# A change to a kernel

A Trainium2 kernel in Tile for eight cores. Each change is traced through the code before it is run; then its result is given, and at the end why.

## The inputs

From the reference program:

~~~python
D_MODEL = 1024
BATCH = 1
SEQ = 512
DEPTH = 1
H_A = 8
DQK_A = D_MODEL // 16
DV_A = D_MODEL // 8
QK_A = H_A * DQK_A
V_A = H_A * DV_A
CHUNK = 64
CONV_K = 4
H_B = 8
HD_B = D_MODEL // 8
W_B = H_B * HD_B
QBLK = 128
D_FF = 4 * D_MODEL
EPS = 1e-6
IN_SIZES = (QK_A, QK_A, V_A, V_A, H_A, H_A, W_B, W_B, W_B, D_MODEL, D_MODEL)
IN_COLS = sum(IN_SIZES)
kernel_name = "hybrid_mlstm_stickbreaking_block"
_drawn_inputs = setup_float32
def setup_float32(seed: int = 0) -> dict:
    key = jax.random.key(0)
    ks = jax.random.split(key, 15)
    n = jax.random.normal
    f32 = jnp.float32
    x = n(ks[0], (BATCH, SEQ, D_MODEL), f32)
    norm_mix_g = 1.0 + 0.1 * n(ks[1], (DEPTH, D_MODEL), f32)
    w_in = n(ks[2], (DEPTH, D_MODEL, IN_COLS), f32) * D_MODEL ** -0.5
    b_if = jnp.concatenate([0.5 * n(ks[3], (DEPTH, H_A), f32),
                            3.0 + 0.5 * n(ks[4], (DEPTH, H_A), f32)], axis=-1)
    b_gate = 0.02 * n(ks[5], (DEPTH, 2 * D_MODEL), f32)
    conv_w = n(ks[6], (DEPTH, CONV_K, 2 * QK_A), f32) * CONV_K ** -0.5
    mlstm_norm_g = 1.0 + 0.1 * n(ks[7], (DEPTH, V_A), f32)
    sb_q_norm_g = 1.0 + 0.1 * n(ks[8], (DEPTH, HD_B), f32)
    sb_k_norm_g = 1.0 + 0.1 * n(ks[9], (DEPTH, HD_B), f32)
    w_out = n(ks[10], (DEPTH, D_MODEL, D_MODEL), f32) * D_MODEL ** -0.5
    norm_mlp_g = 1.0 + 0.1 * n(ks[11], (DEPTH, D_MODEL), f32)
    w_up = n(ks[12], (DEPTH, D_MODEL, D_FF), f32) * D_MODEL ** -0.5
    w_down = n(ks[13], (DEPTH, D_FF, D_MODEL), f32) * D_FF ** -0.5
    return {"x": x, "norm_mix_g": norm_mix_g, "w_in": w_in, "b_if": b_if, "b_gate": b_gate,
            "conv_w": conv_w, "mlstm_norm_g": mlstm_norm_g, "sb_q_norm_g": sb_q_norm_g,
            "sb_k_norm_g": sb_k_norm_g, "w_out": w_out, "norm_mlp_g": norm_mlp_g,
            "w_up": w_up, "w_down": w_down}
def setup_float32(seed=0):
    import zlib
    import numpy as np
    out = dict(_drawn_inputs(seed))
    spreads = {}
    factors = {'b_gate': 8.0, 'sb_q_norm_g': 3.372, 'sb_k_norm_g': 3.151}
    for name, (base, spread) in spreads.items():
        noise = np.random.default_rng([zlib.crc32(name.encode()), seed]).standard_normal(out[name].shape)
        drawn = base * np.exp(spread * noise) if base else spread * noise
        out[name] = __import__('jax').numpy.asarray(drawn.astype(out[name].dtype))
    for name, factor in factors.items():
        out[name] = (out[name] * factor).astype(out[name].dtype)
    return out
def setup_inputs():
    return {k: jnp.asarray(v).astype(jnp.bfloat16) for k, v in setup_float32(0).items()}
~~~

## The kernel

This version passes the check below.

~~~python
import math
from contextlib import ExitStack
from concourse import bass, mybir
from concourse.replica_groups import get_hbm_peer
BF = mybir.dt.bfloat16
F32 = mybir.dt.float32
AF = mybir.ActivationFunctionType
OP = mybir.AluOpType
GROUPS = [list(range(8))]
ET = mybir.EngineType
AX = ("core_a", "core_b", "hbm")
EPS = 1e-6
BIG = 1.0e30
def input_shard_spec():
    return {
        "mlstm_norm_g": (None, AX),
        "w_up": (None, None, "hbm"),
    }
def bc(ap, shape):
    return ap.to_broadcast(shape)
def kernel(tc, ins, outs):
    nc = tc.nc
    PE, ACT, DVE, GP, SP = nc.tensor, nc.scalar, nc.vector, nc.gpsimd, nc.sync
    x_d = ins["x"][0]
    w_in = ins["w_in"][0].rearrange("(k p) c -> p k c", p=128)
    out = outs[0][0]
    pid = SP.partition_id()
    gpid = GP.partition_id()
    with (
        tc.sbuf_pool(name="sb", bufs=1) as sb,
        tc.psum_pool(name="ps", bufs=1) as psp,
        ExitStack() as stack,
    ):
        def S(shape, dt, name, tag=None):
            return sb.tile(shape, dt, name=name, tag=tag or name)
        def P(shape, name, b):
            return psp.tile(shape, F32, name=name, tag="b%d" % b, bufs=1)
        x_sb = S([128, 4, 1024], BF, "x_sb")
        wtok = S([128, 8, 514], BF, "wtok")
        def wload(dst, off):
            SP.dma_start(out=dst, in_=w_in[:, :, bass.ds(pid * 128 + off, 128)])
        for i in range(4):
            SP.dma_start(out=x_sb[:, i, :], in_=x_d[i * 128:(i + 1) * 128, :])
        wload(wtok[:, :, 256:384], 3088)
        vrow1 = S([8, 128], BF, "vrow1")
        ACT.dma_start(out=vrow1[:], in_=ins["norm_mix_g"][0].rearrange("(k p) -> k p", p=128))
        vrowA = S([2, 128], BF, "vrowA")
        vrowB = S([1, 128], BF, "vrowB")
        vrowC = S([6, 128], BF, "vrowC")
        bif = S([128, 2], BF, "bif")
        SP.dma_start(out=vrowA[0:1, :], in_=ins["sb_q_norm_g"][:, :])
        SP.dma_start(out=vrowA[1:2, :], in_=ins["sb_k_norm_g"][:, :])
        wfe = S([128, 8, 512], BF, "wfe")
        w16 = S([128, 8, 16], BF, "w16")
        SP.dma_start(out=vrowB[:], in_=ins["mlstm_norm_g"][:, :])
        SP.dma_start(out=w16[:], in_=w_in[:, :, 3072:3088])
        wload(wtok[:, :, 384:512], 4112)
        SP.dma_start(out=wfe[:, :, 0:64], in_=w_in[:, :, bass.ds(pid * 64, 64)])
        SP.dma_start(out=wfe[:, :, 64:128], in_=w_in[:, :, bass.ds(pid * 64 + 512, 64)])
        wload(wtok[:, :, 0:128], 1024)
        wload(wtok[:, :, 128:256], 5136)
        wload(wfe[:, :, 128:256], 2048)
        wload(wfe[:, :, 256:384], 6160)
        wload(wfe[:, :, 384:512], 7184)
        half = nc.s_assert_within(pid & 1, 0, 1)
        other = nc.s_assert_within((pid + 1) & 1, 0, 1)
        vrowD = S([4, 128], BF, "vrowD")
        gm_v = ins["norm_mlp_g"][0].rearrange("(c s k p) -> c s k p", c=2, s=2, p=128)
        for c in range(2):
            SP.dma_start(out=vrowD[2 * c:2 * c + 2, :], in_=gm_v[c, bass.ds(half, 1)].rearrange("s k p -> (s k) p"))
        wout = S([128, 8, 512], BF, "wout")
        wo_v = ins["w_out"][0].rearrange("(k p) c -> p k c", p=128)
        for c in range(2):
            SP.dma_start(out=wout[:, :, c * 256:c * 256 + 256], in_=wo_v[:, :, bass.ds(half * 256 + c * 512, 256)])
        wup = S([128, 8, 2048], BF, "wup")
        wu_v = ins["w_up"][0].rearrange("(c s k p) n -> p c s k n", c=2, s=2, p=128)
        wdn = S([128, 2, 32, 256], BF, "wdn")
        wd_v = ins["w_down"][0].rearrange("(s k p) c -> p s k c", s=2, p=128)
        def load_up(side, k, a, b):
            src = wu_v[:, k // 2, bass.ds((half, other)[side], 1), k % 2, a:b]
            SP.dma_start(out=wup[:, side * 4 + k, a:b], in_=src.rearrange("p s n -> p (s n)"))
        def load_down(c, side, a, n):
            src = wd_v[:, bass.ds((half, other)[side], 1), a:a + n, bass.ds(half * 256 + c * 512, 256)]
            SP.dma_start(out=wdn[:, c, side * 16 + a:side * 16 + a + n], in_=src.rearrange("p s k c -> p (s k) c"))
        for k in range(4):
            load_up(0, k, 0, 2048)
        for k in range(2):
            load_up(1, k, 0, 2048)
        load_up(1, 2, 0, 1024)
        man = tc.manual_schedule(engines={ET.PE, ET.Activation, ET.DVE, ET.Pool, ET.SP})
        stack.enter_context(man)
        ones_b = S([128, 128], BF, "ones_b")
        DVE.memset(ones_b[:], 1.0)
        negh = S([128, 8], F32, "negh")
        DVE.memset(negh[:], -0.5)
        warm = S([128, 512], BF, "warm")
        DVE.memset(warm[:], 0.0)
        zer = S([128, 512], F32, "zer")
        DVE.memset(zer[:], 0.0)
        negones = S([128, 128], BF, "negones")
        DVE.memset(negones[:], -1.0)
        vaug = S([128, 4, 129], BF, "vaug")
        DVE.memset(vaug[:, :, 128:129], 1.0)
        qkp = S([128, 515], BF, "qkp")
        DVE.memset(qkp[:, 0:3], 0.0)
        ident = S([128, 128], BF, "ident")
        GP.affine_select(out=ident[:], in_=ones_b[:], pattern=[[-1, 128]], compare_op=OP.is_equal, fill=0.0, base=0, channel_multiplier=1)
        GP.dma_start(out=bif[:], in_=ins["b_if"][:, :].rearrange("o (t h) -> o t h", t=2)[:, :, bass.ds(gpid, 1)].rearrange("o t h -> o (t h)").to_broadcast([128, 2]))
        GP.dma_start(out=vrowC[2:6, 0:64], in_=ins["conv_w"][0][:, bass.ds(gpid * 64, 64)])
        GP.dma_start(out=vrowC[2:6, 64:128], in_=ins["conv_w"][0][:, bass.ds(gpid * 64 + 512, 64)])
        GP.dma_start(out=vrowC[0:2, :], in_=ins["b_gate"][0].rearrange("(t c) -> t c", t=2)[:, bass.ds(gpid * 128, 128)])
        yrecv = S([128, 2, 8, 64], BF, "yrecv")
        junk = S([128, 1024], BF, "junk")
        junk2 = S([128, 128], BF, "junk2")
        ACT.activation(out=junk2[:, 0:8], in_=negh[:], func=AF.Softplus)
        def warmup(n, b, cols=512):
            wp = P([128, 512], "warm_ps", b)
            for _ in range(n):
                PE.matmul(wp[:, 0:cols], lhsT=warm[:, 0:128], rhs=warm[:, 0:cols], start=True, stop=True)
        warmup(4, 5)
        vp1 = P([128, 8], "vp1", 5)
        PE.matmul(vp1[:], lhsT=vrow1[:], rhs=ident[0:8, 0:8], start=True, stop=True)
        vc1 = S([128, 8], F32, "vc1")
        hT = S([128, 8, 512], BF, "hT")
        ss = S([128, 4], F32, "ss")
        rx = S([128, 4], F32, "rx")
        vb = S([128, 4, 128], BF, "vb")
        qkn = S([128, 4, 2, 128], BF, "qkn")
        gts = S([128, 4, 2], F32, "gts")
        ssq = S([128, 2, 4], F32, "ssq")
        rq = S([128, 2, 4], F32, "rq")
        qkT = S([128, 2, 512], BF, "qkT")
        gqk = S([128, 2], F32, "gqk")
        vc = S([128, 24], F32, "vc")
        tmx = S([128, 4], F32, "tmx")
        epst = S([128, 4], F32, "epst")
        rxb16 = S([128, 4], BF, "rxb16")
        rxb = S([128, 512], BF, "rxb")
        hN = S([128, 8, 512], BF, "hN")
        u_b = S([128, 128], BF, "u_b")
        ident_f = S([128, 128], F32, "ident_f")
        neg_l = S([128, 128], BF, "neg_l")
        mbig = S([128, 128], F32, "mbig")
        x_own = S([128, 512], BF, "x_own")
        pqs = [P([128, 258], "pq", 2 + i) for i in range(4)]
        tps = {}
        def sumsq(i):
            ACT.activation(out=junk[:], in_=x_sb[:, i, :], func=AF.Square, scale=1.0 / 32, accum_out=ss[:, i:i + 1])
            GP.tensor_scalar(tmx[:, i:i + 1], ss[:, i:i + 1], EPS, None, op0=OP.add)
            GP.tensor_tensor(rx[:, i:i + 1], tmx[:, i:i + 1], negh[:, 0:1], op=OP.pow)
        def xtrans(i):
            for hf in range(2):
                tp = P([128, 4, 128], "tp", hf + 6 * (i % 2))
                tps[i, hf] = tp
                for kk in range(4):
                    k = hf * 4 + kk
                    PE.matmul(tp[:, kk, :], lhsT=x_sb[:, i, k * 128:(k + 1) * 128], rhs=ident[:], start=True, stop=True)
        def xevac(i, hf):
            tp = tps[i, hf]
            dst = hT[:, hf * 4:hf * 4 + 4, i * 128:(i + 1) * 128]
            if (i, hf) == (3, 1):
                for kk in range(4):
                    ACT.activation(out=hT[:, 4 + kk, i * 128:(i + 1) * 128], in_=tp[:, kk, :], func=AF.Copy, scale=vc1[:, 4 + kk:5 + kk])
            else:
                DVE.tensor_tensor(dst, tp[:], bc(vc1[:, hf * 4:hf * 4 + 4].unsqueeze(2), [128, 4, 128]), op=OP.mult)
        def proj(i, t):
            ts = slice(i * 128, (i + 1) * 128)
            sl = slice(0, 128) if t == 0 else slice(128, 258)
            for k in range(8):
                PE.matmul(pqs[i][:, sl], lhsT=hT[:, k, ts], rhs=wtok[:, k, 256 + sl.start:256 + sl.stop], start=(k == 0 and t == 0), stop=(k == 7), skip_group_check=True)
            ACT.activation(out=junk2[:], in_=pqs[i][:, t * 128:(t + 1) * 128], func=AF.Square, scale=128.0 ** -0.5, accum_out=ssq[:, t, i:i + 1])
        def qkpow(t, a, b):
            GP.tensor_tensor(rq[:, t, a:b], ssq[:, t, a:b], epst[:, a:b], op=OP.add)
            GP.tensor_tensor(rq[:, t, a:b], rq[:, t, a:b], negh[:, a:b], op=OP.pow)
        def qkscale(i):
            DVE.tensor_tensor(qkn[:, i, :, :], pqs[i][:, 0:256].rearrange("p (a b) -> p a b", a=2), bc(rq[:, :, i:i + 1], [128, 2, 128]), op=OP.mult)
        def qktrans(i2, b):
            q = P([128, 2, 2, 128], "qkT_ps", b)
            for i in range(2):
                for t in range(2):
                    PE.matmul(q[:, t, i, :], lhsT=qkn[:, 2 * i2 + i, t, :], rhs=ident[:], start=True, stop=True)
            DVE.tensor_tensor(qkT[:, :, i2 * 256:(i2 + 1) * 256], q[:].rearrange("p t i b -> p t (i b)"), bc(gqk[:].unsqueeze(2), [128, 2, 256]), op=OP.mult)
        for i in range(4):
            sumsq(i)
        DVE.tensor_copy(vc1[:], vp1[:])
        for i in range(4):
            xtrans(i)
            xevac(i, 0)
            xevac(i, 1)
        proj(0, 0)
        proj(1, 0)
        for t in range(2):
            GP.tensor_copy(wtok[:, :, 512 + t:513 + t], w16[:, :, bass.ds(gpid + 8 * t, 1)])
        GP.affine_select(out=u_b[:], in_=ones_b[:], pattern=[[1, 128]], compare_op=OP.is_ge, fill=0.0, base=0, channel_multiplier=-1)
        proj(2, 0)
        proj(3, 0)
        DVE.tensor_copy(rxb16[:], rx[:])
        DVE.tensor_scalar(epst[:], tmx[:], EPS, None, op0=OP.mult)
        rxp = P([128, 512], "rxp", 1)
        for i in range(4):
            PE.matmul(rxp[:, i * 128:(i + 1) * 128], lhsT=bc(rxb16[:, i:i + 1], [128, 128]), rhs=ident[:], start=True, stop=True)
        ACT.activation(out=rxb[:], in_=rxp[:], func=AF.Copy)
        vps = P([128, 32], "vps", 0)
        PE.matmul(vps[:, 0:2], lhsT=vrowA[:], rhs=ident[0:2, 0:2], start=True, stop=True, skip_group_check=True)
        PE.matmul(vps[:, 2:8], lhsT=vrowC[:], rhs=ident[0:6, 0:6], start=False, stop=True, skip_group_check=True)
        PE.matmul(vps[:, 20:21], lhsT=vrowB[:], rhs=ident[0:1, 0:1], start=False, stop=True, skip_group_check=True)
        DVE.tensor_copy(gqk[:, 0:1], vps[:, 0:1])
        DVE.tensor_scalar(gqk[:, 1:2], vps[:, 1:2], 128.0 ** -0.5, None, op0=OP.mult)
        DVE.tensor_copy(vc[:, 9:15], vps[:, 2:8])
        DVE.tensor_copy(vc[:, 4:5], vps[:, 20:21])
        DVE.tensor_copy(ident_f[:], ident[:])
        def norm_h(a, b):
            for k in range(a, b):
                DVE.tensor_tensor(hN[:, k, :], hT[:, k, :], rxb[:], op=OP.mult)
        norm_h(0, 2)
        GP.affine_select(out=neg_l[:], in_=negones[:], pattern=[[-1, 128]], compare_op=OP.is_ge, fill=0.0, base=0, channel_multiplier=1)
        GP.affine_select(out=mbig[:], in_=zer[:, 0:128], pattern=[[1, 128]], compare_op=OP.is_ge, fill=BIG, base=0, channel_multiplier=-1)
        qkpow(0, 0, 4)
        GP.tensor_tensor(hN[:, 7, :], hT[:, 7, :], rxb[:], op=OP.mult)
        hbias = S([128, 2], F32, "hbias")
        DVE.tensor_scalar(hbias[:], vc[:, 9:11], 0.5, None, op0=OP.mult)
        spf = S([128, 9], F32, "spf")
        sph = S([128, 2, 2, 4], BF, "sph")
        DVE.memset(spf[:, 0:1], 0.0)
        def gate_pre(i):
            DVE.scalar_tensor_tensor(gts[:, i, :], in0=pqs[i][:, 256:258], scalar=rx[:, i:i + 1], in1=bif[:], op0=OP.mult, op1=OP.add)
        for i in range(4):
            proj(i, 1)
            if i % 2 == 1:
                qkpow(1, i - 1, i + 1)
        gate_pre(0)
        norm_h(2, 4)
        gate_pre(1)
        norm_h(4, 6)
        gate_pre(2)
        gate_pre(3)
        ACT.activation(out=spf[:, 1:5], in_=gts[:, :, 1], func=AF.Softplus, scale=-1.0)
        norm_h(6, 7)
        DVE.tensor_tensor_scan(spf[:, 5:9], spf[:, 0:4], zer[:, 0:4], 0.0, op0=OP.add, op1=OP.add)
        spc = spf[:, 1:9].rearrange("p (a b) -> p a b", a=2)
        qkscale(0)
        qkscale(1)
        DVE.tensor_copy(sph[:, :, 0], spc)
        DVE.tensor_tensor(sph[:, :, 1], spc, sph[:, :, 0], op=OP.subtract)
        qkscale(2)
        qkscale(3)
        pqk = P([128, 512], "pqk", 6)
        for k in range(8):
            PE.matmul(pqk[:], lhsT=wfe[:, k, 0:128], rhs=hN[:, k, :], start=(k == 0), stop=(k == 7))
        ACT.activation(out=qkp[:, 3:515], in_=pqk[:], func=AF.Copy)
        cacc = S([128, 512], F32, "cacc")
        cp = [cacc] + [S([128, 512], F32, "cp%d" % j) for j in range(1, 4)]
        for j in range(4):
            ACT.activation(out=cp[j][:], in_=qkp[:, j:j + 512], func=AF.Copy, scale=vc[:, 11 + j:12 + j])
        GP.tensor_tensor(cp[0][:], cp[0][:], cp[1][:], op=OP.add)
        pvs = {}
        def vproj(i, ks=range(8)):
            if i % 2 == 0 and ks[0] == 0:
                pvs[i // 2] = P([128, 2, 256], "pv", 7 - i // 2)
            pv = pvs[i // 2]
            for k in ks:
                PE.matmul(pv[:, i % 2, :], lhsT=hN[:, k, i * 128:(i + 1) * 128], rhs=wtok[:, k, 0:256], start=(k == 0), stop=(k == 7))
        def vevac(i2):
            pv = pvs[i2]
            DVE.tensor_copy(vaug[:, 2 * i2:2 * i2 + 2, 0:128], pv[:, :, 0:128])
            if i2 == 0:
                vbevac(0)
        def vbevac(i2):
            DVE.tensor_scalar(vb[:, 2 * i2:2 * i2 + 2, :], pvs[i2][:, :, 128:256], 0.5, None, op0=OP.mult)
        vproj(0, range(4))
        qktrans(0, 0)
        vproj(0, range(4, 8))
        qktrans(1, 4)
        pBt = P([128, 512], "pBt", 6)
        pB = pBt[:, 0:8]
        for h in range(2):
            PE.matmul(pB, lhsT=(u_b, ones_b)[h][:], rhs=sph[:, h].rearrange("p a b -> p (a b)"), start=(h == 0), stop=(h == 1), skip_group_check=True)
        pb = S([128, 4], F32, "pb")
        cc_ = S([128, 4], F32, "c_s")
        c16 = S([128, 4], BF, "c16")
        c32 = S([128, 4], F32, "c32")
        DVE.tensor_reduce(out=pb[:], in_=pB.rearrange("p (a b) -> p b a", a=2), op=OP.add, axis=mybir.AxisListType.X)
        DVE.tensor_tensor(cc_[:], gts[:, :, 0], pb[:], op=OP.add)
        DVE.tensor_copy(c16[:], cc_[:])
        DVE.tensor_scalar(c32[:], cc_[:], -math.log(32.0), None, op0=OP.add)
        vproj(1)
        OFF = [0, 512, 1024, 896]
        Z = [P([128, 512], "z0", 1), P([128, 512], "z1", 2), P([128, 512], "z2", 3)]
        zv = [Z[0][:, 0:512], Z[1][:, 0:384], Z[2][:, 0:256], Z[1][:, 384:512]]
        sp = S([128, 1280], BF, "sp")
        at = S([128, 1280], BF, "at")
        wt = S([128, 1280], BF, "wt")
        pt = S([128, 1280], BF, "pt")
        def blk(t, j, a=0, n=None):
            return t[:, OFF[j] + a:OFF[j] + (512 - 128 * j if n is None else a + n)]
        for j in (0, 1, 3, 2):
            PE.matmul(zv[j], lhsT=qkT[:, 1, j * 128:(j + 1) * 128], rhs=qkT[:, 0, j * 128:512], start=(j != 3), stop=False, skip_group_check=True)
        pcb = P([128, 512], "pcb", 5)
        for j in range(4):
            PE.matmul(pcb[:, j * 128:(j + 1) * 128], lhsT=bc(c16[:, j:j + 1], [128, 128]), rhs=ident[:], start=True, stop=True)
        vevac(0)
        DVE.tensor_tensor(cp[2][:], cp[2][:], cp[3][:], op=OP.add)
        DVE.tensor_tensor(cp[0][:], cp[0][:], cp[2][:], op=OP.add)
        mb = S([128, 512], F32, "mb")
        DVE.tensor_tensor_scan(mb[:], pcb[:], zer[:], 0.0, op0=OP.max, op1=OP.max)
        mdg = S([128, 4, 128], F32, "mdg")
        for a, b, z in ((0, 512, Z[0][:]), (512, 1024, Z[1][:]), (1024, 1280, Z[2][:, 0:256])):
            ACT.activation(out=sp[:, a:b], in_=z, func=AF.Softplus)
        h2r = S([128, 4, 128], BF, "h2r")
        uR = S([128, 2050], BF, "uR")
        NP = 2
        CW = 512 // NP
        grecv = [S([128, 8, CW], BF, "gr%d" % c) for c in range(NP)]
        cc = stack.enter_context(tc.collective(replica_groups=GROUPS, shared_outs=[yrecv[:], h2r[:], uR[:]] + [g[:] for g in grecv], sems=10))
        def causal(t):
            for j in (0, 1, 3, 2):
                GP.affine_select(out=blk(t, j, 0, 128), in_=blk(t, j, 0, 128), pattern=[[1, 128]], compare_op=OP.is_gt, fill=0.0, base=0, channel_multiplier=-1)
        causal(sp)
        GP.tensor_tensor(mdg[:], mb[:].rearrange("p (a b) -> p a b", a=4), bc(mbig[:].unsqueeze(1), [128, 4, 128]), op=OP.add)
        th2 = S([128, 512], BF, "th2")
        ACT.activation(out=th2[:], in_=cacc[:], func=AF.Tanh, scale=0.5)
        vproj(2)
        for j in range(4):
            n = 512 - 128 * j
            PE.matmul(zv[j], lhsT=neg_l[:], rhs=blk(sp, j), start=False, stop=(j == 3), skip_group_check=True)
            for j2 in range(j + 1, 4):
                PE.matmul(zv[j][:, (j2 - j) * 128:n], lhsT=negones[:], rhs=blk(sp, j2), start=False, stop=(j2 == 3), skip_group_check=True)
        qk2 = S([64, 2, 512], BF, "qk2")
        for t, a, b in ((0, 0, 512), (1, 0, 128), (1, 128, 512)):
            DVE.scalar_tensor_tensor(qk2[:, t, a:b], in0=th2[64 * t:64 * t + 64, a:b], scalar=1.0, in1=cacc[64 * t:64 * t + 64, a:b], op0=OP.add, op1=OP.mult)
        em = S([128, 4], F32, "em")
        mdx = S([128, 4, 128], F32, "mdx")
        GP.tensor_tensor(mdx[:], mb[:].rearrange("p (a b) -> p a b", a=4), bc(ident_f[:].unsqueeze(1), [128, 4, 128]), op=OP.mult)
        xu = nc.s_assert_within(gpid * 2 - (gpid & 1), 0, 13)
        for c in range(2):
            GP.tensor_copy(x_own[:, c * 256:c * 256 + 256], x_sb[:].rearrange("p i (u f) -> p (i u) f", f=256)[:, bass.ds(xu + 2 * c, 1), :].rearrange("p a b -> p (a b)"))
        for j in range(3):
            ACT.activation(out=blk(wt, j, 128, 384 - 128 * j), in_=mb[:, (j + 1) * 128:512], func=AF.Exp, scale=-1.0, bias=c32[:, j:j + 1])
        for j in (0, 1, 3, 2):
            ACT.activation(out=blk(wt, j, 0, 128), in_=mdg[:, j, :], func=AF.Exp, scale=-1.0, bias=c32[:, j:j + 1])
        for a, b, z in ((0, 512, Z[0][:]), (512, 1024, Z[1][:]), (1024, 1280, Z[2][:, 0:256])):
            ACT.activation(out=at[:, a:b], in_=z, func=AF.Exp)
        causal(at)
        vproj(3)
        vevac(1)
        def gate(t, b, lo=0, hi=512):
            pt_ = P([128, hi - lo], "pgate", b)
            qs = slice(lo, hi)
            for k in range(8):
                PE.matmul(pt_[:], lhsT=wfe[:, k, 128 * (t + 1):128 * (t + 2)], rhs=hN[:, k, qs], start=(k == 0), stop=(k == 7))
            ACT.activation(out=tg[:, t, qs], in_=pt_[:], func=AF.Tanh, scale=0.5, bias=hbias[:, t - 1:t])
        g0 = P([128, 512], "g0", 7)
        def gate0(ks):
            for k in ks:
                PE.matmul(g0[:], lhsT=wfe[:, k, 128:256], rhs=hN[:, k, :], start=(k == 0), stop=(k == 7))
        gate0(range(1))
        tg = S([128, 3, 512], BF, "tg")
        s_ps = [P([128, 512], "s0", 0), P([128, 512], "s1", 4), P([128, 512], "s2", 5)]
        sv = [s_ps[0][:, 0:512], s_ps[1][:, 0:384], s_ps[2][:, 0:256], s_ps[1][:, 384:512]]
        for j in (0, 1, 3, 2):
            PE.matmul(sv[j], lhsT=qk2[:, 1, j * 128:(j + 1) * 128], rhs=qk2[:, 0, j * 128:512], start=True, stop=True, skip_group_check=True)
        for a, b, z in ((0, 512, s_ps[0][:]), (512, 1024, s_ps[1][:]), (1024, 1280, s_ps[2][:, 0:256])):
            DVE.tensor_tensor(pt[:, a:b], z, wt[:, a:b], op=OP.mult)
        vbevac(1)
        g4 = S([128, 1], F32, "g4")
        DVE.tensor_scalar(g4[:], vc[:, 4:5], 0.25, None, op0=OP.mult)
        DVE.tensor_reduce(out=em[:], in_=mdx[:], op=OP.add, axis=mybir.AxisListType.X)
        GP.tensor_tensor(em[:], pb[:], em[:], op=OP.subtract)
        gate0(range(1, 8))
        ACT.activation(out=tg[:, 0, :], in_=g0[:], func=AF.Tanh, scale=0.5)
        ACT.activation(out=em[:], in_=em[:], func=AF.Exp)
        numb = S([128, 4, 128], BF, "numb")
        ssn = S([128, 4], F32, "ssn")
        dd = S([128, 4], F32, "dd")
        d2 = S([128, 4], F32, "d2")
        rn = S([128, 4], F32, "rn")
        dgn = S([128, 4, 128], BF, "dgn")
        npss = []
        for i2 in range(2):
            nps = P([128, 2, 256], "nps", (6, 0)[i2])
            npss.append(nps)
            for ii in range(2):
                i = i2 * 2 + ii
                for j in range(i + 1):
                    PE.matmul(nps[:, ii, 0:129], lhsT=blk(pt, j, (i - j) * 128, 128), rhs=vaug[:, j, :], start=(j == 0), stop=(j == i))
            DVE.tensor_copy(numb[:, 2 * i2:2 * i2 + 2, :], nps[:, :, 0:128])
            for ii in range(2):
                i = i2 * 2 + ii
                ACT.activation(out=junk2[:], in_=numb[:, i, :], func=AF.Square, scale=128.0 ** -0.5, accum_out=ssn[:, i:i + 1])
            den = nps[:, :, 128:129].rearrange("p a b -> p (a b)")
            sl = slice(2 * i2, 2 * i2 + 2)
            DVE.tensor_tensor(dd[:, sl], den, em[:, sl], op=OP.max)
            DVE.scalar_tensor_tensor(dd[:, sl], in0=den, scalar=-1.0, in1=dd[:, sl], op0=OP.mult, op1=OP.max)
            DVE.scalar_tensor_tensor(d2[:, sl], in0=dd[:, sl], scalar=EPS, in1=dd[:, sl], op0=OP.mult, op1=OP.mult)
            GP.tensor_tensor(rn[:, sl], ssn[:, sl], d2[:, sl], op=OP.add)
            GP.tensor_tensor(rn[:, sl], rn[:, sl], negh[:, 0:2], op=OP.pow)
        gate(1, 4)
        gto = S([128, 512], BF, "gto")
        DVE.tensor_scalar(gto[:], tg[:, 0, :], 1.0, g4[:], op0=OP.add, op1=OP.mult)
        for i in range(4):
            DVE.tensor_scalar(dgn[:, i, :], ident[:], rn[:, i:i + 1], None, op0=OP.mult)
        ga = S([128, 512], BF, "ga")
        DVE.scalar_tensor_tensor(ga[:], in0=tg[:, 1, :], scalar=1.0, in1=gto[:], op0=OP.add, op1=OP.mult)
        yb_ps = P([128, 512], "yb_ps", 1)
        for j in range(4):
            PE.matmul(yb_ps[:, j * 128:512], lhsT=vb[:, j, :], rhs=blk(at, j), start=(j == 0), stop=(j == 3), skip_group_check=True)
        def halves(ap):
            return ap.rearrange("p (g q t) -> p q g t", g=4, q=2)
        def gate2(q, b):
            pt_ = P([128, 4, 64], "pgate", b)
            for k in range(8):
                PE.matmul(pt_[:], lhsT=wfe[:, k, 384:512], rhs=halves(hN[:, k, :])[:, q], start=(k == 0), stop=(k == 7))
            ACT.activation(out=tg2[:, q], in_=pt_[:], func=AF.Tanh, scale=0.5, bias=hbias[:, 1:2])
        tg2 = S([128, 2, 4, 64], BF, "tg2")
        gate2(0, 5)
        ya_ps = P([128, 512], "ya_ps", 2)
        for i in range(4):
            PE.matmul(ya_ps[:, i * 128:(i + 1) * 128], lhsT=numb[:, i, :], rhs=dgn[:, i, :], start=True, stop=True)
        t1 = S([128, 2, 4, 64], BF, "t1")
        t2 = S([128, 2, 4, 64], BF, "t2")
        yah = S([128, 4, 64], BF, "yah")
        ysend = S([128, 2, 8, 64], BF, "ysend")
        for q in range(2):
            if q == 0:
                DVE.tensor_tensor(t1[:, 0], halves(ya_ps[:])[:, 0], halves(ga[:])[:, 0], op=OP.mult)
                ACT.activation(out=yah[:], in_=halves(ya_ps[:])[:, 1], func=AF.Copy)
                GP.tensor_tensor(t1[:, 1], yah[:], halves(ga[:])[:, 1], op=OP.mult)
                gate2(1, 3)
            DVE.scalar_tensor_tensor(t2[:, q], in0=tg2[:, q], scalar=1.0, in1=halves(yb_ps[:])[:, q], op0=OP.add, op1=OP.mult)
            k, a = ((6, 1024), (7, 0))[q]
            DVE.tensor_copy(wup[0:1, k, a:a + 1], t1[0:1, q, 0, 0:1])
            load_up(1, k - 4, a, 2048)
            DVE.tensor_tensor(ysend[:, q].rearrange("p (g h) t -> p g h t", h=2), bc(t1[:, q].unsqueeze(2), [128, 4, 2, 64]), bc(t2[:, q].unsqueeze(2), [128, 4, 2, 64]), op=OP.add)
            inc = cc.remote_dma_broadcast_einops(yrecv[:, q], ysend[:, q], remote_sem=cc.sems[q], rearrange="R p S f -> S p R f")
            cc.wait_inc(cc.sems[q], inc, acquire=[yrecv[:, q]])
        load_down(0, 0, 0, 8)
        load_down(0, 0, 8, 8)
        h2 = S([128, 4, 128], BF, "h2")
        x2b = S([128, 4, 128], BF, "x2b")
        x2s = S([128, 4, 128], BF, "x2s")
        uS = S([128, 2050], BF, "uS")
        sqf = S([128, 4], F32, "sqf")
        r2 = S([128, 1], F32, "r2")
        x2h = S([128, 512], F32, "x2h")
        gsend = [S([128, CW], BF, "gs%d" % c) for c in range(NP)]
        outv = out.rearrange("(g p) (c n) -> p g c n", p=128, c=2)
        xps = [P([128, 2, 128], "x2ps", 6), P([128, 2, 128], "x2ps", 7)]
        for m in range(4):
            PE.matmul(xps[m // 2][:, m % 2, :], lhsT=x_own[:, m * 128:(m + 1) * 128], rhs=ident[:], start=(m % 2 == 0), stop=False, skip_group_check=True)
        gps = P([128, 4], "gps", 0)
        PE.matmul(gps[:], lhsT=vrowD[:], rhs=ident[0:4, 0:4], start=True, stop=True)
        ACT.activation(out=vc[:, 0:4], in_=gps[:], func=AF.Copy)
        warmup(4, 4)
        def pair(dst, src, sem):
            for arm in tc.SwitchCoreId([ET.Pool], n=128):
                p = get_hbm_peer(arm.pa)
                cc.remote_dma(dst, src, remote_sem=sem, pid=p.peer_pid, routing_id=p.peer_routing_id, dma_engine_mask=p.peer_dma_mask)
            cc.wait_inc(sem, 16, acquire=[dst])
        for q in range(2):
            for m in range(4):
                for rr in range(8):
                    PE.matmul(xps[m // 2][:, m % 2, q * 64:(q + 1) * 64], lhsT=wout[:, rr, m * 128:(m + 1) * 128], rhs=yrecv[:, q, rr, :], start=False, stop=(rr == 7 and q == 1), skip_group_check=True)
        for m2 in range(2):
            xp = xps[m2]
            ms = slice(2 * m2, 2 * m2 + 2)
            for m in (2 * m2, 2 * m2 + 1):
                DVE.tensor_scalar(h2[:, m, :], xp[:, m - 2 * m2, :], vc[:, m:m + 1], None, op0=OP.mult)
            ACT.activation(out=x2s[:, ms, :], in_=xp[:], func=AF.Square)
            ACT.activation(out=x2b[:, ms, :], in_=xp[:], func=AF.Copy)
        pair(h2r[:], h2[:], cc.sems[2])
        DVE.tensor_copy(wdn[0:1, 0, 16, 0:1], h2[0:1, 0, 0:1])
        load_down(0, 1, 0, 8)
        load_down(0, 1, 8, 8)
        load_down(1, 0, 0, 8)
        load_down(1, 0, 8, 8)
        ups = [P([128, 4, 128], "up", b) for b in (4, 0, 1, 2)]
        def up_part(f4, ks, src, k0):
            for ff in range(4):
                f = f4 * 4 + ff
                for k in ks:
                    PE.matmul(ups[f4][:, ff, :], lhsT=wup[:, k, f * 128:(f + 1) * 128], rhs=src[:, k - k0, :], start=(k == 0 and ff == 0), stop=(k == 7), skip_group_check=True)
        for k in range(4):
            up_part(0, (k,), h2, 0)
        for f4 in range(1, 4):
            up_part(f4, (0, 1, 2, 3), h2, 0)
        sq = P([128, 1], "sq", 5)
        for k in range(4):
            PE.matmul(sq[:], lhsT=x2s[:, k, :], rhs=ones_b[:, 0:1], start=(k == 0), stop=(k == 3))
        DVE.tensor_copy(sqf[:, 0:1], sq[:])
        DVE.tensor_copy(uS[:, 2048:2049], sqf[:, 0:1])
        DVE.tensor_tensor(uS[:, 2049:2050], sqf[:, 0:1], uS[:, 2048:2049], op=OP.subtract)
        xt = P([128, 4, 128], "xt", 3)
        for mm in range(4):
            PE.matmul(xt[:, mm, :], lhsT=x2b[:, mm, :], rhs=ident[:], start=True, stop=True)
        ACT.activation(out=x2h[:], in_=xt[:].rearrange("p a b -> p (a b)"), func=AF.Copy)
        for f4 in range(4):
            up_part(f4, (4, 5, 6, 7), h2r, 4)
            rl = sb.tile([128, 512], F32, name="rl", tag="rl", bufs=2)
            ACT.activation(out=rl[:], in_=ups[f4][:].rearrange("p a b -> p (a b)"), func=AF.Relu)
            DVE.tensor_tensor(uS[:, f4 * 512:(f4 + 1) * 512], rl[:], rl[:], op=OP.mult)
            if f4 % 2 == 1:
                us = slice(f4 * 512 - 512, 2050 if f4 == 3 else 1024)
                pair(uR[:, us], uS[:, us], cc.sems[3 + f4 // 2])
                if f4 == 1:
                    DVE.tensor_copy(wdn[0:1, 1, 16, 0:1], uS[0:1, 1023:1024])
                    load_down(1, 1, 0, 4)
                else:
                    DVE.tensor_copy(wdn[0:1, 1, 20, 0:1], uS[0:1, 2047:2048])
                    load_down(1, 1, 4, 4)
                    load_down(1, 1, 8, 8)
        cols = ((0, 0, 256), (1, 0, 128), (1, 128, 256))
        dns = [P([128, b - a], "dn", bank) for (c, a, b), bank in zip(cols, (6, 7, 3))]
        def down(n, side):
            src = (uS, uR)[side]
            c, a, b = cols[n]
            for f in range(16):
                PE.matmul(dns[n][:], lhsT=src[:, f * 128:(f + 1) * 128], rhs=wdn[:, c, side * 16 + f, a:b], start=(f == 0 and side == 0), stop=(f == 15 and side == 1))
        down(0, 0)
        DVE.tensor_tensor(sqf[:, 1:2], uR[:, 2048:2049], uR[:, 2049:2050], op=OP.add)
        DVE.tensor_tensor(sqf[:, 2:3], sqf[:, 0:1], sqf[:, 1:2], op=OP.add)
        DVE.tensor_scalar(r2[:], sqf[:, 2:3], 1.0 / 1024, EPS, op0=OP.mult, op1=OP.add)
        DVE.reciprocal(r2[:], r2[:])
        def scale(n):
            c, a, b = cols[n]
            DVE.scalar_tensor_tensor(gsend[c][:, a:b], in0=dns[n][:], scalar=r2[:], in1=x2h[:, c * CW + a:c * CW + b], op0=OP.mult, op1=OP.add)
        def finish(c, parts, sem0):
            for n, (a, b) in enumerate(parts):
                inc = cc.remote_dma_broadcast_einops(grecv[c][a:b], gsend[c][a:b], remote_sem=cc.sems[sem0 + n], repeat="R p f -> S p R f")
                cc.wait_inc(cc.sems[sem0 + n], inc, acquire=[grecv[c][a:b]])
            for (a, b), eng in zip(parts, (SP, ACT, SP)):
                eng.dma_start(out=outv[a:b, :, c, :], in_=grecv[c][a:b].rearrange("p (g h) f -> p g (h f)", h=2))
        down(0, 1)
        scale(0)
        finish(0, ((0, 64), (64, 128)), 5)
        down(1, 0)
        down(2, 0)
        for n in (1, 2):
            down(n, 1)
            scale(n)
        finish(1, ((0, 64), (64, 96), (96, 128)), 7)
~~~

## The check

Each version is built for the chip and then run in the instruction-level simulator with its race detector on. The run must end, and the outputs must be finite and agree with the reference within bounds. A version can fail by a data race, a semaphore race, a deadlock, NaN or inf, wrong values, a read of memory that it has not written, or a refusal by the build. The simulator fills memory that was never written with NaN and refuses most reads of bytes that still belong to an earlier tile. Tile gives a tile its slot at its first write; tiles of one tag take their slots in the order in which the code first writes them, while other ready work may be reordered; a deadlock over slots is found when the kernel is built.

## Change 1, to the kernel above

~~~diff
--- before.py
+++ after.py
@@ -86,7 +86,6 @@
             load_up(0, k, 0, 2048)
         for k in range(2):
             load_up(1, k, 0, 2048)
-        load_up(1, 2, 0, 1024)
         man = tc.manual_schedule(engines={ET.PE, ET.Activation, ET.DVE, ET.Pool, ET.SP})
         stack.enter_context(man)
         ones_b = S([128, 128], BF, "ones_b")
@@ -109,7 +108,8 @@
         GP.dma_start(out=vrowC[2:6, 0:64], in_=ins["conv_w"][0][:, bass.ds(gpid * 64, 64)])
         GP.dma_start(out=vrowC[2:6, 64:128], in_=ins["conv_w"][0][:, bass.ds(gpid * 64 + 512, 64)])
         GP.dma_start(out=vrowC[0:2, :], in_=ins["b_gate"][0].rearrange("(t c) -> t c", t=2)[:, bass.ds(gpid * 128, 128)])
-        yrecv = S([128, 2, 8, 64], BF, "yrecv")
+        TQ = ((0, 48), (48, 96), (96, 128))
+        yrecv = [S([128, 8, b - a], BF, "yr%d" % q) for q, (a, b) in enumerate(TQ)]
         junk = S([128, 1024], BF, "junk")
         junk2 = S([128, 128], BF, "junk2")
         ACT.activation(out=junk2[:, 0:8], in_=negh[:], func=AF.Softplus)
@@ -311,7 +311,7 @@
         NP = 2
         CW = 512 // NP
         grecv = [S([128, 8, CW], BF, "gr%d" % c) for c in range(NP)]
-        cc = stack.enter_context(tc.collective(replica_groups=GROUPS, shared_outs=[yrecv[:], h2r[:], uR[:]] + [g[:] for g in grecv], sems=10))
+        cc = stack.enter_context(tc.collective(replica_groups=GROUPS, shared_outs=[h2r[:], uR[:]] + [y[:] for y in yrecv] + [g[:] for g in grecv], sems=11))
         def causal(t):
             for j in (0, 1, 3, 2):
                 GP.affine_select(out=blk(t, j, 0, 128), in_=blk(t, j, 0, 128), pattern=[[1, 128]], compare_op=OP.is_gt, fill=0.0, base=0, channel_multiplier=-1)
@@ -343,31 +343,21 @@
         causal(at)
         vproj(3)
         vevac(1)
-        def gate(t, b, lo=0, hi=512):
-            pt_ = P([128, hi - lo], "pgate", b)
-            qs = slice(lo, hi)
-            for k in range(8):
-                PE.matmul(pt_[:], lhsT=wfe[:, k, 128 * (t + 1):128 * (t + 2)], rhs=hN[:, k, qs], start=(k == 0), stop=(k == 7))
-            ACT.activation(out=tg[:, t, qs], in_=pt_[:], func=AF.Tanh, scale=0.5, bias=hbias[:, t - 1:t])
         g0 = P([128, 512], "g0", 7)
         def gate0(ks):
             for k in ks:
                 PE.matmul(g0[:], lhsT=wfe[:, k, 128:256], rhs=hN[:, k, :], start=(k == 0), stop=(k == 7))
         gate0(range(1))
-        tg = S([128, 3, 512], BF, "tg")
+        tg = S([128, 512], BF, "tg")
         s_ps = [P([128, 512], "s0", 0), P([128, 512], "s1", 4), P([128, 512], "s2", 5)]
         sv = [s_ps[0][:, 0:512], s_ps[1][:, 0:384], s_ps[2][:, 0:256], s_ps[1][:, 384:512]]
         for j in (0, 1, 3, 2):
             PE.matmul(sv[j], lhsT=qk2[:, 1, j * 128:(j + 1) * 128], rhs=qk2[:, 0, j * 128:512], start=True, stop=True, skip_group_check=True)
         for a, b, z in ((0, 512, s_ps[0][:]), (512, 1024, s_ps[1][:]), (1024, 1280, s_ps[2][:, 0:256])):
             DVE.tensor_tensor(pt[:, a:b], z, wt[:, a:b], op=OP.mult)
-        vbevac(1)
-        g4 = S([128, 1], F32, "g4")
-        DVE.tensor_scalar(g4[:], vc[:, 4:5], 0.25, None, op0=OP.mult)
         DVE.tensor_reduce(out=em[:], in_=mdx[:], op=OP.add, axis=mybir.AxisListType.X)
         GP.tensor_tensor(em[:], pb[:], em[:], op=OP.subtract)
-        gate0(range(1, 8))
-        ACT.activation(out=tg[:, 0, :], in_=g0[:], func=AF.Tanh, scale=0.5)
+        gate0(range(1, 6))
         ACT.activation(out=em[:], in_=em[:], func=AF.Exp)
         numb = S([128, 4, 128], BF, "numb")
         ssn = S([128, 4], F32, "ssn")
@@ -377,13 +367,16 @@
         dgn = S([128, 4, 128], BF, "dgn")
         npss = []
         for i2 in range(2):
-            nps = P([128, 2, 256], "nps", (6, 0)[i2])
+            nps = P([128, 2, 256], "nps", (4, 0)[i2])
             npss.append(nps)
             for ii in range(2):
                 i = i2 * 2 + ii
                 for j in range(i + 1):
                     PE.matmul(nps[:, ii, 0:129], lhsT=blk(pt, j, (i - j) * 128, 128), rhs=vaug[:, j, :], start=(j == 0), stop=(j == i))
             DVE.tensor_copy(numb[:, 2 * i2:2 * i2 + 2, :], nps[:, :, 0:128])
+        gate0(range(6, 8))
+        for i2 in range(2):
+            nps = npss[i2]
             for ii in range(2):
                 i = i2 * 2 + ii
                 ACT.activation(out=junk2[:], in_=numb[:, i, :], func=AF.Square, scale=128.0 ** -0.5, accum_out=ssn[:, i:i + 1])
@@ -394,45 +387,74 @@
             DVE.scalar_tensor_tensor(d2[:, sl], in0=dd[:, sl], scalar=EPS, in1=dd[:, sl], op0=OP.mult, op1=OP.mult)
             GP.tensor_tensor(rn[:, sl], ssn[:, sl], d2[:, sl], op=OP.add)
             GP.tensor_tensor(rn[:, sl], rn[:, sl], negh[:, 0:2], op=OP.pow)
-        gate(1, 4)
+        vbevac(1)
+        g4 = S([128, 1], F32, "g4")
+        DVE.tensor_scalar(g4[:], vc[:, 4:5], 0.25, None, op0=OP.mult)
+        ACT.activation(out=tg[:], in_=g0[:], func=AF.Tanh, scale=0.5)
         gto = S([128, 512], BF, "gto")
-        DVE.tensor_scalar(gto[:], tg[:, 0, :], 1.0, g4[:], op0=OP.add, op1=OP.mult)
-        for i in range(4):
-            DVE.tensor_scalar(dgn[:, i, :], ident[:], rn[:, i:i + 1], None, op0=OP.mult)
         ga = S([128, 512], BF, "ga")
-        DVE.scalar_tensor_tensor(ga[:], in0=tg[:, 1, :], scalar=1.0, in1=gto[:], op0=OP.add, op1=OP.mult)
+        def tv(ap, q, g=4):
+            return ap.rearrange("p (g t) -> p g t", g=g)[:, :, TQ[q][0]:TQ[q][1]]
+        def fl(ap, q, lo=0):
+            a, b = TQ[q]
+            return ap[:, 4 * a + lo * (b - a):4 * b]
+        def pv3(ap, q):
+            return fl(ap, q).rearrange("p (g t) -> p g t", g=4)
+        tgs = [S([128, 512], BF, "tgs%d" % t) for t in range(2)]
+        gps2 = [P([128, 512], "pg1", 3), P([128, 512], "pg2", 5)]
         yb_ps = P([128, 512], "yb_ps", 1)
-        for j in range(4):
-            PE.matmul(yb_ps[:, j * 128:512], lhsT=vb[:, j, :], rhs=blk(at, j), start=(j == 0), stop=(j == 3), skip_group_check=True)
-        def halves(ap):
-            return ap.rearrange("p (g q t) -> p q g t", g=4, q=2)
-        def gate2(q, b):
-            pt_ = P([128, 4, 64], "pgate", b)
+        ya_ps = P([128, 512], "ya_ps", 2)
+        t1 = S([128, 512], BF, "t1")
+        t2 = S([128, 512], BF, "t2")
+        ysend = [S([128, 8, b - a], BF, "ys%d" % q) for q, (a, b) in enumerate(TQ)]
+        def gate(t, q):
             for k in range(8):
-                PE.matmul(pt_[:], lhsT=wfe[:, k, 384:512], rhs=halves(hN[:, k, :])[:, q], start=(k == 0), stop=(k == 7))
-            ACT.activation(out=tg2[:, q], in_=pt_[:], func=AF.Tanh, scale=0.5, bias=hbias[:, 1:2])
-        tg2 = S([128, 2, 4, 64], BF, "tg2")
-        gate2(0, 5)
-        ya_ps = P([128, 512], "ya_ps", 2)
+                PE.matmul(fl(gps2[t], q), lhsT=wfe[:, k, 128 * (t + 2):128 * (t + 3)], rhs=tv(hN[:, k, :], q), start=(k == 0), stop=(k == 7), skip_group_check=True)
+            ACT.activation(out=fl(tgs[t], q), in_=fl(gps2[t], q), func=AF.Tanh, scale=0.5, bias=hbias[:, t:t + 1])
+        def yb(q):
+            for j in range(4):
+                PE.matmul(fl(yb_ps, q, j), lhsT=vb[:, j, :], rhs=tv(blk(at, j), q, 4 - j), start=(j == 0), stop=(j == 3), skip_group_check=True)
+        def dgns(i2):
+            for i in (2 * i2, 2 * i2 + 1):
+                DVE.tensor_scalar(dgn[:, i, :], ident[:], rn[:, i:i + 1], None, op0=OP.mult)
+        def gas(q):
+            DVE.scalar_tensor_tensor(pv3(ga, q), in0=pv3(tgs[0], q), scalar=1.0, in1=tv(gto[:], q), op0=OP.add, op1=OP.mult)
+        def t1s(q):
+            DVE.tensor_tensor(pv3(t1, q), tv(ya_ps[:], q), pv3(ga, q), op=OP.mult)
+        def t2s(q):
+            DVE.scalar_tensor_tensor(fl(t2, q), in0=fl(tgs[1], q), scalar=1.0, in1=fl(yb_ps, q), op0=OP.add, op1=OP.mult)
+        ups_gated = (((2, 0, 1024),), ((2, 1024, 1536),), ((2, 1536, 2048), (3, 0, 2048)))
+        def send(q):
+            n = TQ[q][1] - TQ[q][0]
+            for k, a, b in ups_gated[q]:
+                DVE.tensor_copy(wup[0:1, 4 + k, a:a + 1], fl(t1, q)[0:1, 0:1])
+                load_up(1, k, a, b)
+            DVE.tensor_tensor(ysend[q][:].rearrange("p (g h) t -> p g h t", h=2), bc(pv3(t1, q).unsqueeze(2), [128, 4, 2, n]), bc(pv3(t2, q).unsqueeze(2), [128, 4, 2, n]), op=OP.add)
+            inc = cc.remote_dma_broadcast_einops(yrecv[q][:], ysend[q][:], remote_sem=cc.sems[(0, 1, 10)[q]], rearrange="R p S f -> S p R f")
+            cc.wait_inc(cc.sems[(0, 1, 10)[q]], inc, acquire=[yrecv[q][:]])
+        gate(0, 0)
+        yb(0)
+        gate(1, 0)
+        gate(0, 1)
+        yb(1)
+        dgns(0)
+        DVE.tensor_scalar(gto[:], tg[:], 1.0, g4[:], op0=OP.add, op1=OP.mult)
+        gas(0)
+        dgns(1)
+        t2s(0)
         for i in range(4):
             PE.matmul(ya_ps[:, i * 128:(i + 1) * 128], lhsT=numb[:, i, :], rhs=dgn[:, i, :], start=True, stop=True)
-        t1 = S([128, 2, 4, 64], BF, "t1")
-        t2 = S([128, 2, 4, 64], BF, "t2")
-        yah = S([128, 4, 64], BF, "yah")
-        ysend = S([128, 2, 8, 64], BF, "ysend")
-        for q in range(2):
-            if q == 0:
-                DVE.tensor_tensor(t1[:, 0], halves(ya_ps[:])[:, 0], halves(ga[:])[:, 0], op=OP.mult)
-                ACT.activation(out=yah[:], in_=halves(ya_ps[:])[:, 1], func=AF.Copy)
-                GP.tensor_tensor(t1[:, 1], yah[:], halves(ga[:])[:, 1], op=OP.mult)
-                gate2(1, 3)
-            DVE.scalar_tensor_tensor(t2[:, q], in0=tg2[:, q], scalar=1.0, in1=halves(yb_ps[:])[:, q], op0=OP.add, op1=OP.mult)
-            k, a = ((6, 1024), (7, 0))[q]
-            DVE.tensor_copy(wup[0:1, k, a:a + 1], t1[0:1, q, 0, 0:1])
-            load_up(1, k - 4, a, 2048)
-            DVE.tensor_tensor(ysend[:, q].rearrange("p (g h) t -> p g h t", h=2), bc(t1[:, q].unsqueeze(2), [128, 4, 2, 64]), bc(t2[:, q].unsqueeze(2), [128, 4, 2, 64]), op=OP.add)
-            inc = cc.remote_dma_broadcast_einops(yrecv[:, q], ysend[:, q], remote_sem=cc.sems[q], rearrange="R p S f -> S p R f")
-            cc.wait_inc(cc.sems[q], inc, acquire=[yrecv[:, q]])
+        gate(1, 1)
+        gate(0, 2)
+        yb(2)
+        gate(1, 2)
+        t1s(0)
+        send(0)
+        for q in (1, 2):
+            gas(q)
+            t1s(q)
+            t2s(q)
+            send(q)
         load_down(0, 0, 0, 8)
         load_down(0, 0, 8, 8)
         h2 = S([128, 4, 128], BF, "h2")
@@ -450,16 +472,15 @@
         gps = P([128, 4], "gps", 0)
         PE.matmul(gps[:], lhsT=vrowD[:], rhs=ident[0:4, 0:4], start=True, stop=True)
         ACT.activation(out=vc[:, 0:4], in_=gps[:], func=AF.Copy)
-        warmup(4, 4)
         def pair(dst, src, sem):
             for arm in tc.SwitchCoreId([ET.Pool], n=128):
                 p = get_hbm_peer(arm.pa)
                 cc.remote_dma(dst, src, remote_sem=sem, pid=p.peer_pid, routing_id=p.peer_routing_id, dma_engine_mask=p.peer_dma_mask)
             cc.wait_inc(sem, 16, acquire=[dst])
-        for q in range(2):
+        for q, (a, b) in enumerate(TQ):
             for m in range(4):
                 for rr in range(8):
-                    PE.matmul(xps[m // 2][:, m % 2, q * 64:(q + 1) * 64], lhsT=wout[:, rr, m * 128:(m + 1) * 128], rhs=yrecv[:, q, rr, :], start=False, stop=(rr == 7 and q == 1), skip_group_check=True)
+                    PE.matmul(xps[m // 2][:, m % 2, a:b], lhsT=wout[:, rr, m * 128:(m + 1) * 128], rhs=yrecv[q][:, rr, :], start=False, stop=(rr == 7 and q == 2), skip_group_check=True)
         for m2 in range(2):
             xp = xps[m2]
             ms = slice(2 * m2, 2 * m2 + 2)
~~~

### Trace

1. The diff in order.
 - `load_up(1, 2, 0, 1024)` leaves the preload block.
 - `yrecv` becomes three tiles `yr0..2`, [128,8,48], [128,8,48] and [128,8,32].
 - `shared_outs` lists seven tiles and `sems` goes from 10 to 11.
 - The old `gate` goes, and `tg` shrinks to [128,512].
 - `vbevac(1)` and `g4` move later, and `gate0` is split 1, 5, 2.
 - `nps` moves from banks 6, 0 to 4, 0, and its loop is split in two.
 - Gates 1 and 2 go to `pg1` (b3) and `pg2` (b5). `yb`, `t1`, `t2` and `ysend` are cut by `TQ`. `tg2` and `yah` go.
 - `warmup(4, 4)` goes, and the `wout` loop runs over `TQ`.

2. Are all bytes of `wup` still loaded? Side 1, k = 0 and 1 remain in the preload. `ups_gated` gives (2, 0..1024), (2, 1024..1536), (2, 1536..2048) and (3, 0..2048). Rows 6 and 7 are therefore filled without gap or overlap. Each load is preceded by `DVE.tensor_copy(wup[0:1, 4 + k, a:a + 1], fl(t1, q)[0:1, 0:1])`. That element lies inside the range the DMA then rewrites, so Tile orders the DMA after the copy. `up_part(f4, (4, 5, 6, 7), ...)` reads them later in code order. Closed.

3. Bank occupants by tag.
 - b4: `s1`, `nps`0, then `ups[0]`. `s1` is read last by the second `pt` multiply, which precedes the `nps` matmuls that need `pt`.
 - b0: `s0`, `nps`1, `gps`, `ups[1]`.
 - b3: `z2`, `pg1`, `xt`. The last reader of `z2` is the Exp into `at[1024:1280]`.
 - b5: `s2`, `pg2`, `sq`.
 - b6: `pv`1, `xps[0]`. `pv`1 is now held until the moved `vbevac(1)`, and `nps` no longer asks for b6.
 - b7: `g0`, `xps[1]`, released by the tanh into `tg`.

 First writes follow code order in each tag, and no two live tiles share a bank.

4. Can the moved `vbevac(1)` close a cycle? PE's `yb(0)` needs `vb[:, 2:4]`. DVE reaches `vbevac(1)` after the `pt` multiplies, the `em` reduce, both `numb` copies and the `dd`/`d2` steps. Those need `em` from Pool then ACT's Exp, and the `nps` matmuls. PE runs `nps`0, `nps`1 and `gate0(range(6, 8))` before `yb(0)`, and none of these needs `vb`. ACT runs Exp on `em`, four Squares on `numb`, then tanh on `g0`. Each input comes from earlier PE, DVE or Pool work, so there is no cycle.

5. `g0` accumulation: k=0 has `start`, k=1..5 follow, then k=6, 7 with `stop` at 7. Between them only banks 0 and 4 (and the `s` banks) are written. The Trainium skill's PSUM page says `first_mm` clears the bits of its own 2 KiB bank only, so the partial sum in bank 7 survives.

6. Gate columns. `fl(x, q)` gives 0:192, 192:384 and 384:512. `tv(hN[:, k, :], q)` gives [128,4,48], again 48, then 32: 192, 192, 128 elements, equal to the outputs. For t=0 the weights are `wfe[..., 256:384]` with `hbias[:, 0:1]`; for t=1 they are 384:512 with `hbias[:, 1:2]`. Both match the old gates 1 and 2. The second slice's `start=True` clears the bits of the whole bank, but slice 0 has ended by then, and the data stay.

7. Does PE write bank 3 while ACT reads it? `gate(0, 1)` writes columns 192:384 while ACT may still be reading 0:192 of the same tile. The hardware would report a collision. Tile orders any same-bank pair of two engines within a tensor, so `gate(0, 1)` waits for the tanh of `gate(0, 0)`. ACT's earlier work there does not depend on `gate(0, 1)`. The same holds on b5.

8. `yb` slices. For j=0, q=0: output 0:192, rhs four groups of 48. For j=2, q=1: `fl` starts at 192+2·48=288 and ends at 384, so 96 columns; rhs has two groups of 48. For j=3, q=2: 384+96=480 to 512, 32 columns; rhs one group of 32. Column 4a + g·n + t holds token 128g + a + t, and group 0 of `blk(at, j)` is token block j. Bits are cleared by j=0 over every column of the slice, and all later j add. Is a flat output with a 3-D rhs legal? Element counts agree and the output is contiguous; no printed rule rejects it, though the passing gates gave both sides the same dims. This remains a small doubt about the builder.

9. `yb(2)` comes after `t2s(0)` in code, and both use bank 1. Thus PE waits for DVE there. DVE reaches `t2s(0)` through `dgns(0)`, `gto`, `gas(0)` and `dgns(1)`, which need `rn`, `tg` and `tgs[0]` slice 0. `t2s(0)` needs `tgs[1]` slice 0 from `gate(1, 0)`, issued earlier on PE. The `ya` matmuls need `dgn`, which precedes `t2s(0)` on DVE. Nothing DVE needs stands behind `yb(2)`. `t1s(0)` then waits for `ya`, already ahead on PE.

10. Elementwise operands. `t1s` has one PSUM input (`ya_ps`) and `t2s` one (`yb_ps`), so the rule against two PSUM tensor inputs on VectorE is kept. Pool receives only SBUF operands. All start at partition 0. Names first used after their definition include `g4`, `gto`, `tgs`, `dgn` and `npss`; the removed `halves`, `tg2` and `yah` have no later use.

11. Exchange. Each `ysend[q]` is [128,8,n], with S = 2g + h and n = 48, 48, 32, written wholly by the add before the broadcast. `yrecv[q]` has the same shape. Semaphores: 0, 1, 10 here; 2 for `h2r`; 3, 4 for `uR`; 5, 6 and 7, 8, 9 in `finish`. All 11 are distinct uses. Each wait has its own semaphore, so no transfer's count can satisfy another's wait. The body of the collective helper is not printed.

12. `wout`: columns a:b of `xps` are 0:48, 48:96, 96:128, together 128. The `x_own` identity products covered all 128 columns, with `start` at even m; every later matmul adds. `stop` moves to q == 2 and rr == 7. Rows rr of `yrecv[q]` are the eight senders. The removed warmup produced no read value.

13. Space: `tg` drops 2048 bytes, `tg2` 1024 and `yah` 512; `tgs` adds 2048. `yrecv` and `ysend` stay at 2048 bytes each. The total falls by 1536.

14. No fault was found. The riskiest access is PE writing later slices of `pg1`, `pg2` and `yb_ps` while ACT or DVE reads earlier ones. It is closed because each slice belongs to one tile, `gps2 = [P([128, 512], "pg1", 3), ...]` and `yb_ps`, whose same-bank accesses Tile serialises. What remains is the builder's handling of flat outputs with grouped rhs and of the smaller broadcasts. The forecast is that the version passes.

Verdict before the run: it passes the check (chance of passing: 84 in 100).

### Result

The version passed the check.

## Why change 1 passed

A near version deadlocked:

~~~text
concourse.bass_interp.DeadlockException: Deadlock detected!
Tile nps_593 (needed by I-594, InstMatmult from kernel.py::375) is waiting for a slot of tag 'b6' of pool 'ps' (bufs=1); all of that tag's slots are held by pv_496.
If the tiles on a line above must be live at the same time, raise bufs= for their tag or give some of them another tag.
Core 0, ins I-595, InstMatmult from kernel.py::375 deadlocked waiting for instruction I-594, InstMatmult from kernel.py::375 to start in instruction I-595
Core 0, ins I-596, InstMatmult from kernel.py::375 deadlocked waiting for instruction I-594, InstMatmult from kernel.py::375 to start in instruction I-596
[cut]
~~~

From that version to this one:

~~~diff
--- before.py
+++ after.py
@@ -368,5 +368,5 @@
         npss = []
         for i2 in range(2):
-            nps = P([128, 2, 256], "nps", (6, 0)[i2])
+            nps = P([128, 2, 256], "nps", (4, 0)[i2])
             npss.append(nps)
             for ii in range(2):
@@ -402,5 +402,5 @@
             return fl(ap, q).rearrange("p (g t) -> p g t", g=4)
         tgs = [S([128, 512], BF, "tgs%d" % t) for t in range(2)]
-        gps2 = [P([128, 512], "pg1", 4), P([128, 512], "pg2", 5)]
+        gps2 = [P([128, 512], "pg1", 3), P([128, 512], "pg2", 5)]
         yb_ps = P([128, 512], "yb_ps", 1)
         ya_ps = P([128, 512], "ya_ps", 2)
~~~

The easiest place to break was the move of `vbevac(1)`. It is the last reader of `pv` number 1, in bank tag `b6`. After the move it stands behind the `numb` copies and the `dd`/`d2` steps on VectorE, and those need both `nps` tiles.

The near version kept `nps` number 0 on `b6`. Its run says the `nps` tile is waiting for a slot of tag `b6`, "all of that tag's slots are held by pv_496". With one slot per tag, the `nps` matmuls wait for `vbevac(1)` to free `pv`, while `vbevac(1)` waits in VectorE's program order behind reads of `nps`. That is a cycle found at build time.

Here `(4, 0)[i2]` puts `nps` 0 on `b4`. Its earlier holder is `s1`, last read by the second `pt` multiply, which comes before the `nps` matmuls and before `vbevac(1)`. The next request for `b6` is `xps[0]`, after `vbevac(1)`.

The second differing line is not part of that cycle. It spares `pg1` a wait for VectorE's reads of `nps` 0, which now sits on `b4`: `pg1` leaves `b4` for `b3`, whose holder `z2` is read last by the Exp into `at[:, 1024:1280]`, earlier on ScalarE. One slot per tag comes from the code and the message. That `manual_schedule` keeps each engine in code order is not printed, but the deadlock bears it out: the inputs of `vbevac(1)` were already written, and running it early would have freed `b6`.

The trace in hindsight. Step 3, with step 4, decided it: `nps` no longer asks for `b6`, and `pv` 1 is held only until `vbevac(1)`.

Step 8's doubt about a flat output with a grouped rhs is settled by the run: the build accepted it and the values agreed. Step 7's ordering of bank 3 and bank 5 within one tile raised nothing in the detector; the chip was not run.

False: step 4 says VectorE "reaches `vbevac(1)` after the `pt` multiplies, the `em` reduce, both `numb` copies and the `dd`/`d2` steps. Those need `em` from Pool then ACT's Exp". Only the `dd`/`d2` steps, not the others, need that `em`; the conclusion stands. Step 3's list is incomplete: it leaves out banks 1 and 2 and the later `dn` tiles on `b6`, `b7` and `b3`; the diff changes none of their tags. Step 11 rested on the collective helper, which is not printed.

To carry over. When the last reader of a PSUM tile is moved later on a fixed-order engine, check every later tile of the same bank tag whose readers now stand before that reader on that engine.
